# A change to a kernel

A Trainium2 kernel in raw Bass. Each change is traced through the code before it is run; then its result is given, and at the end why.

## The inputs

From the reference program:

~~~python
D_MODEL = 1024
BATCH = 1
SEQ = 256
DEPTH = 1
N_META = 16
N_HEADS = 16
N_KV_HEADS = 4
HEAD_DIM = 64
Q_PER_KV = N_HEADS // N_KV_HEADS
Q_DIM = N_HEADS * HEAD_DIM
KV_DIM = N_KV_HEADS * HEAD_DIM
WINDOW = 128
ATT_BLOCK = 128
N_BUCKETS = 32
MAX_DISTANCE = 128
SSM_EXPAND = 2
D_INNER = SSM_EXPAND * D_MODEL
SSM_HEAD_DIM = 64
N_SSM_HEADS = D_INNER // SSM_HEAD_DIM
N_GROUPS = 4
HEADS_PER_GROUP = N_SSM_HEADS // N_GROUPS
D_STATE = 128
CONV_WIDTH = 4
CONV_DIM = D_INNER + 2 * N_GROUPS * D_STATE
CHUNK = 128
DT_MIN = 0.001
DT_MAX = 0.1
N_EXPERTS = 32
TOP_K = 4
D_FF = D_MODEL
SWIGLU_ALPHA = 1.702
SWIGLU_LIMIT = 7.0
MOE_BLOCK = 256
N_BRANCHES = 2
EPS = 1e-5
IN_SIZES = (Q_DIM, KV_DIM, KV_DIM, D_INNER, CONV_DIM, N_SSM_HEADS, N_BRANCHES * D_MODEL)
IN_DIM = sum(IN_SIZES)
kernel_name = "hybrid_swa_ssd_moe_block"
_drawn_inputs = setup_inputs
def setup_inputs(seed: int = 0) -> dict:
    key = jax.random.key(seed)
    ks = jax.random.split(key, 24)
    def nrm(k, shape, scale):
        return jax.random.normal(k, shape, jnp.float32) * scale
    def gain(k, shape):
        return 1.0 + nrm(k, shape, 0.02)
    dt0 = jnp.exp(jax.random.uniform(ks[8], (DEPTH, N_SSM_HEADS), jnp.float32)
                  * (math.log(DT_MAX) - math.log(DT_MIN)) + math.log(DT_MIN))
    return {
        "x": nrm(ks[0], (BATCH, SEQ, D_MODEL), 1.0),
        "meta_tokens": nrm(ks[1], (N_META, D_MODEL), 1.0),
        "rel_bias": nrm(ks[2], (N_BUCKETS, N_HEADS), 0.5),
        "norm_mix_g": gain(ks[3], (DEPTH, D_MODEL)),
        "w_in": nrm(ks[4], (DEPTH, D_MODEL, IN_DIM), D_MODEL ** -0.5),
        "attn_sinks": nrm(ks[5], (DEPTH, N_HEADS), 0.5),
        "conv_w": nrm(ks[6], (DEPTH, CONV_WIDTH, CONV_DIM), CONV_WIDTH ** -0.5),
        "conv_b": nrm(ks[7], (DEPTH, CONV_DIM), 0.01),
        "dt_bias": dt0 + jnp.log(-jnp.expm1(-dt0)),
        "a_log": jnp.log(jax.random.uniform(ks[9], (DEPTH, N_SSM_HEADS), jnp.float32, 1.0, 16.0)),
        "d_skip": gain(ks[10], (DEPTH, N_SSM_HEADS)),
        "ssm_norm_g": gain(ks[11], (DEPTH, D_INNER)),
        "w_attn_br": nrm(ks[12], (DEPTH, Q_DIM, D_MODEL), Q_DIM ** -0.5),
        "w_ssm_br": nrm(ks[13], (DEPTH, D_INNER, D_MODEL), D_INNER ** -0.5),
        "w_out": nrm(ks[14], (DEPTH, D_MODEL, D_MODEL), D_MODEL ** -0.5),
        "norm_ffn_g": gain(ks[15], (DEPTH, D_MODEL)),
        "w_router": nrm(ks[16], (DEPTH, D_MODEL, N_EXPERTS), D_MODEL ** -0.5),
        "b_router": nrm(ks[17], (DEPTH, N_EXPERTS), 0.01),
        "w_exp_in": nrm(ks[18], (DEPTH, N_EXPERTS, D_MODEL, 2 * D_FF), D_MODEL ** -0.5),
        "b_exp_in": nrm(ks[19], (DEPTH, N_EXPERTS, 2 * D_FF), 0.01),
        "w_exp_out": nrm(ks[20], (DEPTH, N_EXPERTS, D_FF, D_MODEL), D_FF ** -0.5),
        "b_exp_out": nrm(ks[21], (DEPTH, N_EXPERTS, D_MODEL), 0.01),
        "norm_final_g": gain(ks[22], (D_MODEL,)),
    }
def setup_inputs(seed=0):
    import zlib
    import numpy as np
    out = dict(_drawn_inputs(seed))
    spreads = {}
    factors = {'attn_sinks': 8.0, 'b_exp_in': 8.0, 'b_exp_out': 8.0, 'norm_final_g': 2.83}
    for name, (base, spread) in spreads.items():
        noise = np.random.default_rng([zlib.crc32(name.encode()), seed]).standard_normal(out[name].shape)
        drawn = base * np.exp(spread * noise) if base else spread * noise
        out[name] = jnp.asarray(drawn.astype(out[name].dtype))
    for name, factor in factors.items():
        out[name] = (out[name] * factor).astype(out[name].dtype)
    return out
~~~

## The kernel

This version passes the check below. Parts that the changes do not touch are left out, as marked.

~~~python
import math
from contextlib import ExitStack
import numpy as np
import concourse.bass as bass
from concourse import mybir
F32 = mybir.dt.float32
BF16 = mybir.dt.bfloat16
U32 = mybir.dt.uint32
I32 = mybir.dt.int32
ALU = mybir.AluOpType
ACT = mybir.ActivationFunctionType
AX = mybir.AxisListType.X
P = 128
D = 1024
KT = D // P
META = 16
SEQ = 256
NT = META + SEQ
BLK = 128
HEADS, KV, HD = 16, 4, 64
NB, MAXD, WINDOW = 32, 128, 128
DI = 2048
SH = 32
# ... lines 24 to 27 left out
E = 32
FF = 1024
CAP = 64
PASSES = SEQ // CAP
EPS = 1e-5
# ... lines 33 to 39 left out
SLOTS = 12
SLOT = 2048
FSLOTS = 7
PARTS = 6
BUF = 2 * SLOT
NEG = -1e30
VL = 400
LK = NT + META + BLK
def distance_one_hots():
# ... lines 49 to 56 left out
    oh = np.zeros((NB + 1, 2, VL), np.float32)
# ... lines 58 to 61 left out
    def __init__(self, eng, sem, base=0):
        self.eng, self.sem, self.base, self.n = eng, sem, base, 0
    def link(self, ins):
        self.n += 1
        ins.then_inc(self.sem, 1)
        self.eng.wait_ge(self.sem, self.base + self.n)
def hybrid_layer(nc, x, meta, rel, g_mix, w_in, sinks, conv_w, conv_b, dt_bias, a_log, d_skip, g_ssm,
                 w_att, w_ssm, w_out, g_ffn, w_rt, b_rt, w1, b1, w2, b2, g_fin, c_sq, c_oh, out):
    ctx = ExitStack()
    with ctx:
        def sb(name, shape, dt=F32):
            return ctx.enter_context(nc.sbuf_tensor(name, shape, dt))
        def sem(name):
            return ctx.enter_context(nc.semaphore(name))
        ring = sb("ring", [P, SLOTS, SLOT])
        squares = sb("squares", [P, 5, P])
        ident, tri_le, tri_gt, ones, iota2 = (squares[:, i, :] for i in range(5))
        wdt = sb("wdt", [P, KT, SH])
        wrt = sb("wrt", [P, KT, E])
        rows = sb("rows", [P, 2, P])
        cols = sb("cols", [P, 152])
        col_cw, col_cb = cols[:, 0:96], cols[:, 96:120]
        col_gmix, col_gffn, col_gssm = cols[:, 120:128], cols[:, 128:136], cols[:, 136:152]
        dtb, alog, dskip, brt = (sb(n, [P, 32]) for n in ("dtb", "alog", "dskip", "brt"))
        sink_nat, sink_p = sb("sink_nat", [P, HEADS]), sb("sink_p", [P, HEADS])
        half_neg = sb("half_neg", [P, 8])
        ssq, rstd = sb("ssq", [P, 8]), sb("rstd", [P, 8])
        dts = sb("dts", [P, 7, 96])
# ... lines 90 to 93 left out
        arena = sb("arena", [P, 25408])
        def at(off, *shape, dt=F32):
            n = int(np.prod(shape))
            words = n if dt != BF16 else n // 2
            v = arena[:, off:off + words]
            if dt != F32:
                v = v.bitcast(dt)
            if len(shape) == 1:
                return v
            names = "abcd"[:len(shape)]
            return v.rearrange(f"p ({' '.join(names)}) -> p {' '.join(names)}",
                               **{names[i]: shape[i] for i in range(len(shape))})
# ... lines 106 to 110 left out
        R = 11520
# ... lines 112 to 137 left out
        sq_scratch = at(R + 12544, 512)
        yT = at(S0, 16, SEQ)
        mT = at(0, KT, SEQ)
# ... lines 141 to 158 stand in the diff
        SM = R + 13312
        gsel = at(SM, 2, CAP, dt=BF16)
        bsel = at(SM + 64, CAP, dt=BF16)
        pos = at(SM + 96, 2, 40)
        wtok = at(SM + 176, 2, 40)
        ident3 = at(SM + 256, 40)
        ofl = at(SM + 296, 8)
# ... lines 166 to 177 stand in the diff
        bias_rows = nc.dram_tensor("bias_rows", (HEADS, 2, VL), F32, kind="Internal").ap()
        slot_loaded = [sem(f"slot_loaded{i}") for i in range(SLOTS)]
        slot_used = sem("slot_used")
        even_loaded = [sem(f"even_loaded{i}") for i in range(PARTS)]
        odd_loaded = [sem(f"odd_loaded{i}") for i in DOUBLED]
        x_in, const_in, vec_in, row_in, rel_in = (sem(n) for n in ("x_in", "const_in", "vec_in", "row_in", "rel_in"))
        toep_out, toep_in, xres_in, b1_in, b1_spread, b2_in, gfin_in, out_done = (sem(n) for n in (
            "toep_out", "toep_in", "xres_in", "b1_in", "b1_spread", "b2_in", "gfin_in", "out_done"))
        dve_chain, act_chain = sem("dve_chain"), sem("act_chain")
        zeros_set, sq_done, ssq_ready, rstd_ready, un_ready, acc_final, tail_chain = (sem(n) for n in (
            "zeros_set", "sq_done", "ssq_ready", "rstd_ready", "un_ready", "acc_final", "tail_chain"))
        tile_ready, tile_saved = sem("tile_ready"), sem("tile_saved")
        rows_T, cols_saved, tab_ready, avec_ready, avec_saved = (sem(n) for n in (
            "rows_T", "cols_saved", "tab_ready", "avec_ready", "avec_saved"))
        a_ready, cum_ready, decay_ready, alog_exp, nabs_ready, dt_exp = (sem(n) for n in (
            "a_ready", "cum_ready", "decay_ready", "alog_exp", "nabs_ready", "dt_exp"))
        qk_ready, logit_done, max_ready, exp_ready, p_ready, pt_ready, ptm_saved, ptb_saved, pv_ready, ya_saved = (
            sem(n) for n in ("qk_ready", "logit_done", "max_ready", "exp_ready", "p_ready", "pt_ready",
                             "ptm_saved", "ptb_saved", "pv_ready", "ya_saved"))
        conv_ready, csig_ready, xs_ready, tr_ready, tr_saved, xdec0_ready, st0_ready, st0_saved, z_ready, z_saved = (
            sem(n) for n in ("conv_ready", "csig_ready", "xs_ready", "tr_ready", "tr_saved", "xdec0_ready",
                             "st0_ready", "st0_saved", "z_ready", "z_saved"))
        au_ready, seg_ready, e_ready, m_ready, y_ready, y_done, yn_ready = (sem(n) for n in (
# ... lines 201 to 209 stand in the diff
                             "esig_ready", "hs_ready", "hT_ready", "hT_saved"))
        b_ready, gw_ready, ye_saved, last_sc_ready, fin_ready = (sem(n) for n in (
            "b_ready", "gw_ready", "ye_saved", "last_sc_ready", "fin_ready"))
        def cols_of(w, c0, kt=KT, k0=0, n=256):
            return w[k0 * P:(k0 + kt) * P, c0:c0 + n].rearrange("(k p) c -> p k c", p=P)
        def slot_view(s, *shape):
            names = "abc"[:len(shape)]
            return ring[:, s, 0:int(np.prod(shape))].rearrange(
                f"p ({' '.join(names)}) -> p {' '.join(names)}", **{names[i]: shape[i] for i in range(len(shape))})
        chunks = []
        def add(*parts):
# ... lines 221 to 226 left out
        for j in range(2):
            for r in range(0, 4, 2):
                parts = []
# ... lines 230 to 241 left out
        def att_branch_chunk(dp):
            parts = []
# ... lines 244 to 247 left out
            return add(*parts)
        ca = [att_branch_chunk(dp) for dp in range(2)]
        cs = []
        for dp in range(4):
            if dp >= 2:
                ca.append(att_branch_chunk(dp))
# ... lines 254 to 265 stand in the diff
        T_X = 23
        T_Y = T_X + 24
        T_END = T_Y + 16
# ... lines 269 to 274 left out
        released = [None] * FRONT
        released[ck], released[cvv] = (tile_ready, T_K + 2), (tile_ready, T_V + 3)
        for i, n in enumerate(cq):
            released[n] = (tile_ready, T_Q[2 * i + 1] + 1)
        for i, n in enumerate(cx):
            released[n] = (tile_ready, T_X + 2 * i + 2)
        for i, pair in enumerate(cz):
            for n in pair:
                released[n] = (z_ready, 2 * i + 2)
        for dp in range(4):
            for n in cg[dp]:
# ... lines 286 to 293 stand in the diff
            return bank[4 if it else 7]
        GATE_FIRST = 5
        gate_before = [int(t in (1, 4, 6)) for t in range(8)]
# ... lines 297 to 302 left out
        def expert_arrived(eng, i, t, pair, odd):
            _, loaded = expert_buf(i, odd)
            eng.wait_ge(loaded, (pair if i in DOUBLED else t) * 16 + 16)
        w1_v = w1.rearrange("e (s p k) c -> e s p (k c)", p=P, k=2)
        w2_v = w2.rearrange("e (h p r) n -> e h p (r n)", p=P, r=4)
        def expert_sources(e, ahead=0):
            one = bass.ds(e, 1)
            src = [w1_v[ahead:][one, s].rearrange("e p f -> p (e f)") for s in range(4)]
            src += [w2_v[ahead:][one, h].rearrange("e p f -> p (e f)") for h in range(2)]
            return src
        G_PASS, EXP = E + 2, E + 1
        block = ctx.enter_context(nc.Block())
        @block.sync
        def _(sp):
            sp.dma_start(xin[:, 1:3, :], x.rearrange("(c p) d -> p c d", p=P)).then_inc(x_in, 16)
            sp.dma_start(xin[0:META, 0, :], meta).then_inc(x_in, 16)
            sp.wait_ge(row_in, 5 * 16)
            def fetch(i, src, odd):
                dst, loaded = expert_buf(i, odd)
                if i >= 4:
                    dst = dst.rearrange("p (c f) -> p c f", c=2)
                sp.dma_start(dst, src).then_inc(loaded, 16)
            sources = expert_sources(0), expert_sources(1)
            for n, parts in enumerate(chunks):
                if n == ca[0] + FSLOTS + 1:
                    sp.wait_ge(y_done, 8)
                    for i in range(2):
                        fetch(i, sources[0][i], 0)
# ... lines 331 to 351 stand in the diff
                    fetch(i, sources[i], odd)
            def single(sources, odd, used):
                for i in range(DOUBLED.stop, PARTS):
                    sp.wait_ge(slot_used, used + (i + 1))
                    fetch(i, sources[i], odd)
            def step(e, odd, used):
                sources, following = expert_sources(e), expert_sources(e, 1)
                doubled(following, 1 - odd, used)
                single(sources, odd, used)
            def last_two(used):
                single(expert_sources(E - 2), 0, used)
                sources = expert_sources(E - 1)
# ... lines 364 to 374 left out
            with sp.If(more):
# ... lines 376 to 383 left out
                sp.wait_ge(slot_used, PASSES * E * PARTS - PARTS + 1)
            sp.wait_ge(slot_used, E * PARTS - PARTS + 1)
            sp.dma_start(gfin, bass.AP(g_fin.tensor, 0, [[0, P], [1, D]])).then_inc(gfin_in, 16)
            for c in range(2):
                sp.wait_ge(fin_ready, c + 1)
                sp.dma_start(out[c * P:(c + 1) * P, :], fin[:, c, :]).then_inc(out_done, 16)
            sp.wait_ge(out_done, 32)
        @block.gpsimd
# ... lines 392 to 398 stand in the diff
                pool.tensor_tensor(rstd[:, a:b], ssq[:, a:b], half_neg[:, a:b],
                                   ALU.pow).then_inc(rstd_ready, 1)
            rsqrt(0)
            for dst, src, n in ((dtb, dt_bias, SH), (alog, a_log, SH), (dskip, d_skip, SH), (brt, b_rt, E),
                                (sink_nat, sinks, HEADS)):
                pool.dma_start(dst[:, :], bass.AP(src.tensor, 0, [[0, P], [1, n]])).then_inc(vec_in, 16)
            pool.dma_start(wdt[:, :, :], cols_of(w_in, COL_DT, n=SH)).then_inc(vec_in, 16)
            pool.dma_start(wrt[:, :, :].rearrange("p (s k) e -> p s k e", k=2), w_rt.rearrange("(s p k) e -> p s k e", p=P, k=2)).then_inc(vec_in, 16)
# ... lines 407 to 412 left out
            with nc.allow_non_contiguous_dma(reason="short runs of the bias"):
                pool.dma_start(toep[:, :, 0:META], toeplitz(0, 0, META)).then_inc(toep_in, 16)
                pool.dma_start(toep[:, :, META:NT], toeplitz(META, 1, SEQ)).then_inc(toep_in, 16)
                pool.dma_start(toep[:, :, NT:NT + META], toeplitz(BLK, 0, META)).then_inc(toep_in, 16)
                pool.dma_start(toep[:, :, NT + META:LK], toeplitz(BLK + META, 1, BLK)).then_inc(toep_in, 16)
            for n in range(1, 7):
                rsqrt(n)
                if n == 2:
                    pool.wait_ge(y_done, 8)
                    pool.dma_start(xres, x.rearrange("(c p) d -> p c d", p=P)).then_inc(xres_in, 16)
                    pool.wait_ge(tile_ready, T_END)
                    pool.dma_start(b1raw[0:E, :], b1).then_inc(b1_in, 16)
# ... lines 425 to 432 stand in the diff
                        pool.dma_start(ysb[CAP * half:CAP * half + E, :], b2[:, 512 * half:512 * half + 512]).then_inc(b2_in, 16)
        @block.scalar
        def _(act):
# ... lines 436 to 438 left out
            act.dma_start(rows[0:96, 0, :], conv_w.rearrange("w (i c) -> (w i) c", c=P)).then_inc(row_in, 16)
            act.dma_start(rows[96:120, 0, :], conv_b.rearrange("(i c) -> i c", c=P)).then_inc(row_in, 16)
            act.dma_start(rows[0:8, 1, :], g_mix.rearrange("(i c) -> i c", c=P)).then_inc(row_in, 16)
            act.dma_start(gffn4[0:4, :], g_ffn.rearrange("(s c) -> s c", s=4)).then_inc(row_in, 16)
            act.dma_start(rows[8:24, 1, :], g_ssm.rearrange("(i c) -> i c", c=P)).then_inc(row_in, 16)
            def squared(ins, val):
                ins.then_inc(sq_done, 1)
                act.wait_ge(sq_done, val)
            act.wait_ge(x_in, 32)
            act.wait_ge(zeros_set, 1)
            for c, r in ((0, META), (1, P), (2, P)):
                squared(sc.activation(uT.rearrange("p k n -> p (k n)")[0:r, 0:D], xin[0:r, c, :], ACT.Square,
                                      accum_out=ssq[0:r, c:c + 1]), c + 1)
# ... lines 452 to 464 left out
            def saved(ins):
# ... lines 466 to 488 left out
            def att_exp(t):
                act.wait_ge(max_ready, t + 1)
                for half in range(2):
                    for n, (a, b) in enumerate(((0, NT), (NT, LK))):
                        ch.link(sc.activation(logit[:, t % 2, half, a:b], logit[:, t % 2, half, a:b], ACT.Exp,
                                              bias=stats[:, 1, 2 * half + n:2 * half + n + 1],
                                              accum_out=stats[:, 3, 2 * half + n:2 * half + n + 1]))
# ... lines 496 to 582 left out
            for it in range(8):
# ... lines 584 to 588 left out
                squared(sc.activation(sq_scratch, zy[:, c, 512 * g:512 * g + 512], ACT.Square,
                                      accum_out=ssq[:, it:it + 1]), 3 + it + 1)
            for i in range(16):
# ... lines 592 to 616 stand in the diff
            def expert(t):
                for half in range(2):
                    act.wait_ge(glu_ready, t * 2 + half + 1)
                    sc.activation(sig[:, half, :], glu[:, half, :], ACT.Sigmoid, scale=ALPHA).then_inc(esig_ready, 1)
                s2_save(t + 1)
                for half in range(2):
                    act.wait_ge(hT_ready, t * 2 + half + 1)
                    sc.activation(hT[:, half, :, :], bank[4 + half][:, 0:256].rearrange("p (b n) -> p b n", b=2),
                                  ACT.Copy).then_inc(hT_saved, 1)
                act.wait_ge(slot_used, t * PARTS + PARTS)
                sc.activation(ysb, bank[6][:, :], ACT.Copy).then_inc(ye_saved, 1)
            act.wait_ge(s2_ready, 1)
            sc.activation(s2[:, 0:P], bank[6][:, 0:P], ACT.Copy).then_inc(ye_saved, 1)
            sc.activation(s2[:, P:SEQ], bank[6][:, P:SEQ], ACT.Copy).then_inc(s2_saved, 1)
# ... lines 631 to 635 left out
                with act.Fori(E, PASSES * E) as t:
                    expert(t)
# ... lines 638 to 644 stand in the diff
            ch = Chain(dve, dve_chain)
            def done(ins, s, val):
                ins.then_inc(s, 1)
                dve.wait_ge(s, val)
            ch.link(v.memset(half_neg[:, :], -0.5))
            ch.link(v.memset(ssq[:, :], 1.0))
# ... lines 651 to 808 left out
            def ssd_post(it):
# ... lines 810 to 815 left out
                for i in range(2):
                    for j in range(2):
                        src = bank[2 + j][:, :].rearrange("p (q i o d) -> p q i o d", q=2, i=2, o=2)[:, :, i, i, :]
# ... lines 819 to 831 left out
            for it in range(8):
# ... lines 833 to 838 left out
                    group_scale(0)
                if it == 5:
# ... lines 841 to 846 stand in the diff
                    dve.wait_ge(b1_in, 16)
                    ch.link(v.tensor_copy(b1all[0:E, :], b1raw[0:E, :]))
                    ch.link(v.tensor_tensor(b1raw[0:E, :], b1raw[0:E, :], b1all[0:E, :], ALU.subtract))
                    ch.link(v.tensor_copy(b1mid[0:E, :], b1raw[0:E, :]))
                    ch.link(v.tensor_tensor(b1raw[0:E, :], b1raw[0:E, :], b1mid[0:E, :], ALU.subtract))
                    done(v.tensor_copy(b1lo[0:E, :], b1raw[0:E, :]), b1_ready, 1)
# ... lines 853 to 912 stand in the diff
                ins.then_inc(g_ready, 1)
            def bias_row(col):
                v.tensor_copy(bsel[0:3 * E, :], ident3[0:3 * E, bass.ds(col, 1)].to_broadcast([3 * E, CAP])).then_inc(b_ready, 1)
# ... lines 916 to 921 left out
            def usel_save(n):
                dve.wait_ge(gat_ready, n + 1)
                v.tensor_tensor(usel, bank[7][:, :].rearrange("p (k s) -> p k s", k=KT),
                                col_gffn.unsqueeze(2).to_broadcast([P, KT, CAP]), ALU.mult).then_inc(usel_ready, 1)
            def expert(t, e, b):
                for half in range(2):
# ... lines 928 to 932 left out
                    done(v.tensor_scalar(glu[:, half, :], hv[:, :, 0], LIMIT, None, ALU.min), glu_ready, t * 2 + half + 1)
                    ch.link(v.tensor_scalar(lin[:, half, :], hv[:, :, 1], -LIMIT, LIMIT, ALU.max, ALU.min))
                    ch.link(v.scalar_tensor_tensor(lin[:, half, :], lin[:, half, :], 1.0, glu[:, half, :], ALU.add, ALU.mult))
                    dve.wait_ge(esig_ready, t * 2 + half + 1)
                    v.tensor_tensor(hsw[:, half, :], lin[:, half, :], sig[:, half, :], ALU.mult).then_inc(hs_ready, 1)
                usel_save(t + b + 1)
# ... lines 939 to 946 stand in the diff
                    w2x = gwt.rearrange("p c (h s) -> p c h s", h=2)[:, :, :, 0:E]
# ... lines 948 to 954 stand in the diff
            first_of_pass(None)
            base = ch.n
# ... lines 957 to 962 left out
            with dve.If(more):
                after = ch.n
                EXTRA = 1
                with dve.Fori(0, PASSES - 1) as b:
                    ch.base, ch.n = b * (EXTRA + E * PER) + after, 0
                    dve.wait_ge(gw_ready, b * EXP + (EXP + 1))
# ... lines 969 to 975 left out
                        expert(b * E + e + E, e, b + 1)
            tail = Chain(dve, tail_chain)
# ... lines 978 to 984 stand in the diff
                for n in range(2):
                    ins = v.scalar_tensor_tensor(fin[:, c, 512 * n:512 * n + 512], bank[2 * c + n][:, :], rstd[:, 4 + c:5 + c],
# ... lines 987 to 989 left out
        def _(pe):
            tn = nc.tensor
            def mm(o, lhsT, rhs, first, last):
                return tn.matmul(o, lhsT, rhs, start=first, stop=last, skip_group_check=True)
# ... lines 994 to 1117 left out
            def conv_transposes(i):
# ... lines 1119 to 1124 left out
                src = bT[:, i, :] if i < 4 else xs[:, i % 3, :]
# ... lines 1126 to 1216 left out
            for i in range(16):
# ... lines 1218 to 1221 left out
                for c in range(2):
                    ins = tn.transpose(b[:, P * c:P * c + P], zy[:, c, P * i:P * i + P], ident)
                ready(ins)
                if i in (3, 7):
                    branch(1, (i // 4,))
            for j in range(2, 12):
# ... lines 1228 to 1276 stand in the diff
                    for part in range(3):
                        for c in range(2):
                            ins = mm(bank[7][:, CAP * k:CAP * k + CAP], upart[:, part, c, P * k:P * k + P],
                                     gsel[:, c, :], part == 0 and c == 0, part == 2 and c == 1)
                ins.then_inc(gat_ready, 1)
# ... lines 1282 to 1294 left out
            def expert(t, b, pair, odd):
# ... lines 1296 to 1300 left out
                pe.wait_ge(usel_ready, t + b + 1)
                for i in range(4):
                    expert_arrived(pe, i, t, pair, odd)
                    w = expert_buf(i, odd)[0].rearrange("p (k h m c r) -> p k h m c r", k=2, h=2, c=2, r=4)
                    for half in range(2):
                        for kk in range(2):
                            k = 2 * i + kk
                            for c in range(2):
                                ins = mm(bank[4 + half][64 * c:64 * c + 64, :], usel[:, k, :], w[:, kk, half, :, c, :],
                                         False, k == KT - 1)
                        if i == 3 and half == 0:
                            ins.then_inc(hid_ready, 1)
# ... lines 1313 to 1318 stand in the diff
                    pe.wait_ge(hs_ready, t * 2 + half + 1)
                    for q in range(2):
                        ins = tn.transpose(bank[4 + half][:, P * q:P * q + P], hsw[:, half, q::2], ident)
                    ins.then_inc(hT_ready, 1)
                pe.wait_ge(s2_saved, t + 2)
                for half in range(2):
# ... lines 1325 to 1327 left out
                    for c in range(2):
                        for q in range(2):
                            for n in range(2):
                                ins = mm(bank[6][64 * n:64 * n + 64, :], hT[:, half, q, 64 * c:64 * c + 64],
# ... lines 1332 to 1340 stand in the diff
                for odd in range(2):
                    expert(pair * 2 + odd, 0, pair, odd)
            more = pe.value_load(ofl[0:1, 0:1].bitcast(I32), min_val=0, max_val=1)
            with pe.If(more):
                with pe.Fori(0, PASSES - 1) as b:
                    gather(b * G_PASS + G_PASS)
# ... lines 1347 to 1385 left out
~~~

## The check

Each version is built for the chip and then run in the instruction-level simulator with its race detector on. The run must end, and the outputs must be finite and agree with the reference within bounds. A version can fail by a data race, a semaphore race, a deadlock, NaN or inf, wrong values, a read of memory that it has not written, or a refusal by the build. The simulator fills memory that was never written with NaN and refuses most reads of bytes that still belong to an earlier tile.

## Change 1, to the kernel above

~~~diff
--- before.py
+++ after.py
@@ -141,18 +141,20 @@
         gsig = ring[:, SLOTS - 2:SLOTS, :].rearrange("p s (a b) -> p (s a) b", b=512)
         gmul = at(R + 12288, 2, 512)
         gffn4 = at(2176, 256)
-        acc = xres = ures = at(4224, 2, D)
-        un = at(R + 4096, 2, D)
-        u2T = at(2176, KT, SEQ)
+        acc = xres = at(4224, 2, D)
+        squared_out = at(R + 4096, 512)
+        u2T = at(R + 12288, KT, P)
         upart = at(R + 10240, 3, 2, D, dt=BF16)
         b1raw = at(R + 10240, 2 * FF)
         b1all = at(10496, 2 * FF, dt=BF16)
         b1mid, b1lo = at(R + 4096, 2 * FF, dt=BF16), at(R + 5120, 2 * FF, dt=BF16)
-        ysb = at(4224, 512)
-        rt = at(4736, 16, 64)
-        glu, sig = at(4736, 2, 256), at(5248, 2, 256)
-        s2 = at(5760, SEQ)
-        gwt = at(6016, 2, P)
+        ysb = at(R + 5632, 512)
+        glu, sig = at(4736, 2, 256), at(4224, 2, 256)
+        s2 = wdt[:, :, :].rearrange("p k h -> p (k h)")
+        gwt = rows[:, :, :]
+        router_words = dts[:, :, :].rearrange("p a b -> p (a b)")
+        lg, mk, left, off, expl = (router_words[:, 64 * i:64 * i + 64].rearrange("p (c e) -> p c e", c=2) for i in range(5))
+        gsel0 = router_words[:, 320:448].rearrange("p (c n) -> p c n", c=2)
         usel = at(R + 4096, KT, CAP)
         hT = at(R + 4608, 2, 2, P)
         lin = hsw = at(R + 5120, 2, 256)
@@ -166,12 +168,10 @@
         maskb = at(SM + 304, 2, E, dt=BF16)
         tri_lt_b, ones_b = at(SM + 336, P, dt=BF16), at(SM + 400, P, dt=BF16)
         topv, negm, wsum = at(SM + 464, 2, 8), at(SM + 480, 2, 1), at(SM + 484, 2, 1)
-        topi = at(SM + 488, 2, 8).bitcast(U32)
-        topf, tope = at(SM + 504, 2, 8), at(SM + 520, 2, 8)
         def ring_pair(j):
             return ring[:, 2 * j:2 * j + 2, :].rearrange("p s w -> p (s w)")
         even_bufs = [at(6400, BUF), ring_pair(4), at(R, BUF), at(R + 6144, BUF), ring_pair(1), ring_pair(5)]
-        odd_bufs = [ring_pair(0), ring_pair(2), ring_pair(3), at(0, BUF)]
+        odd_bufs = [ring_pair(3), ring_pair(2), ring_pair(0), at(0, BUF)]
         DOUBLED = range(len(odd_bufs))
         gfin, fin = odd_bufs[0][:, 0:D], odd_bufs[0][:, D:3 * D].rearrange("p (c d) -> p c d", c=2)
         bank = [ctx.enter_context(nc.psum_tensor(f"bank{i}", [P, 512], F32)) for i in range(8)]
@@ -201,9 +201,10 @@
             "au_ready", "seg_ready", "e_ready", "m_ready", "y_ready", "y_done", "yn_ready"))
         gate_ready, gate_saved, branch_used, gsig_ready, m_done, h_ready, h_done = (sem(n) for n in (
             "gate_ready", "gate_saved", "branch_used", "gsig_ready", "m_done", "h_ready", "h_done"))
-        u2_ready, u2_saved, lg_ready, b2_cleared, topexp_in, topexp_ready, mask_ready, rank_ready, up_done, resid_done = (
-            sem(n) for n in ("u2_ready", "u2_saved", "lg_ready", "b2_cleared", "topexp_in", "topexp_ready", "mask_ready", "rank_ready", "up_done", "resid_done",
-                             ))
+        u2_ready, u2_saved, u2_last_saved, lg_ready, b2_cleared, topexp_in, topexp_ready, mask_ready, rank_ready, u_ready = (
+            sem(n) for n in ("u2_ready", "u2_saved", "u2_last_saved", "lg_ready", "b2_cleared", "topexp_in", "topexp_ready",
+                             "mask_ready", "rank_ready", "u_ready"))
+        wo_half, gat_half, usel_half = sem("wo_half"), sem("gat_half"), sem("usel_half")
         b1_ready, flag_ready, hid_ready = sem("b1_ready"), sem("flag_ready"), sem("hid_ready")
         g_ready, gat_ready, s2_ready, s2_saved, usel_ready, glu_ready, esig_ready, hs_ready, hT_ready, hT_saved = (
             sem(n) for n in ("g_ready", "gat_ready", "s2_ready", "s2_saved", "usel_ready", "glu_ready",
@@ -254,12 +255,15 @@
             cs.append([add((K8, cols_of(w_ssm, 256 * dp, k0=k0))) for k0 in (0, 8)])
         co = [add((lambda s: slot_view(s, 2, 1024), cols_of(w_out, 0, kt=2, k0=2 * i, n=1024))) for i in range(4)]
         FRONT = len(chunks)
-        loaded_at, seen = [], [0] * SLOTS
+        slot_of = [n % FSLOTS for n in range(FRONT - 4)] + [4, 5, 0, 1]
+        loaded_at, seen, before, held = [], [0] * SLOTS, [], [None] * SLOTS
         for n, parts in enumerate(chunks):
-            seen[n % FSLOTS] += 16 * len(parts)
-            loaded_at.append(seen[n % FSLOTS])
+            seen[slot_of[n]] += 16 * len(parts)
+            loaded_at.append(seen[slot_of[n]])
+            before.append(held[slot_of[n]])
+            held[slot_of[n]] = n
         def arrived(eng, n):
-            eng.wait_ge(slot_loaded[n % FSLOTS], loaded_at[n])
+            eng.wait_ge(slot_loaded[slot_of[n]], loaded_at[n])
         T_U, T_K, T_V = 0, 8, 10
         T_DT, T_DTT = 17, 19
         T_Q = [13, 14, 15, 16, 18, 20, 21, 22]
@@ -286,8 +290,6 @@
                 released[n] = (gate_ready, 2 * dp + 2)
             for bi, n in enumerate((ca[dp], *cs[dp])):
                 released[n] = (branch_used, branch_order.index((dp, bi)) + 1)
-        for n in co:
-            released[n] = (h_ready, 2)
         def z_bank(it):
             return bank[5 if it else 3]
         def cb_bank(it):
@@ -331,21 +333,24 @@
                 if n == co[0]:
                     sp.wait_ge(tile_ready, T_END)
                     fetch(2, sources[0][2], 0)
+                if n == co[2]:
+                    sp.wait_ge(*released[held[FSLOTS - 1]])
+                    fetch(0, sources[1][0], 1)
                 if n >= FSLOTS:
-                    sp.wait_ge(*released[n - FSLOTS])
+                    sp.wait_ge(*released[before[n]])
                 for dst, src in parts:
-                    sp.dma_start(dst(n % FSLOTS), src).then_inc(slot_loaded[n % FSLOTS], 16)
+                    sp.dma_start(dst(slot_of[n]), src).then_inc(slot_loaded[slot_of[n]], 16)
             def first_experts():
                 sp.wait_ge(branch_used, 12)
                 fetch(3, sources[0][3], 0)
                 fetch(4, sources[0][4], 0)
                 sp.wait_ge(m_done, 8)
                 fetch(5, sources[0][5], 0)
-                sp.wait_ge(h_ready, 2)
-                for i in range(3):
+                sp.wait_ge(wo_half, 1)
+                fetch(1, sources[1][1], 1)
+                sp.wait_ge(h_ready, 3)
+                for i in range(2, 4):
                     fetch(i, sources[1][i], 1)
-                sp.wait_ge(lg_ready, 1)
-                fetch(3, sources[1][3], 1)
             def doubled(sources, odd, used):
                 for i in DOUBLED:
                     sp.wait_ge(slot_used, used + (i + 1))
@@ -392,7 +397,7 @@
         def _(pool):
             pool.dma_start(ohs[0:NB + 1, :, :], c_oh).then_inc(rel_in, 16)
             pool.dma_start(tab[0:NB, 0, :], rel).then_inc(rel_in, 16)
-            norms = ((0, 3), (0, 4), (4, 8), (0, 1), (1, 2), (4, 5), (5, 6))
+            norms = ((0, 3), (0, 4), (4, 8), (4, 5), (5, 6), (4, 5), (5, 6))
             def rsqrt(n):
                 pool.wait_ge(ssq_ready, n + 1)
                 a, b = norms[n]
@@ -425,8 +430,8 @@
                     pool.wait_ge(b1_ready, 1)
                     pool.dma_start(b1all[E:2 * E, :], b1mid[0:E, :]).then_inc(b1_spread, 16)
                     pool.dma_start(b1all[2 * E:3 * E, :], b1lo[0:E, :]).then_inc(b1_spread, 16)
-                if n == 3:
-                    pool.wait_ge(up_done, 1)
+                if n == 4:
+                    pool.wait_ge(b1_spread, 32)
                     pool.memset(ysb, 0.0).then_inc(b2_cleared, 1)
                     pool.wait_ge(b2_cleared, 1)
                     for half in range(2):
@@ -592,25 +597,36 @@
                 act.wait_ge(tile_ready, T_Y + i + 1)
                 saved(sc.activation(yT[:, i, :], bank[4 + i % 4][:, 0:SEQ], ACT.Copy,
                                     scale=col_gssm[:, i:i + 1]))
-            for c in range(2):
-                act.wait_ge(h_done, 2 * c + 2)
-                act.wait_ge(b1_spread, 32)
-                squared(sc.activation(un[:, c, :], acc[:, c, :], ACT.Square, accum_out=ssq[:, c:c + 1]), 11 + c + 1)
-                for k in range(KT):
-                    if k % 4 == 0:
-                        act.wait_ge(u2_ready, 2 * c + k // 4 + 1)
-                    ins = sc.activation(u2T[:, k, P * c:P * c + P], bank[4 + 2 * c + k // 4][:, P * (k % 4):P * (k % 4) + P],
+            def h_square(c, n):
+                act.wait_ge(h_done, n + 1 if c == 0 else 3 + 2 * n)
+                squared(sc.activation(squared_out, acc[:, c, 512 * n:512 * n + 512], ACT.Square,
+                                      accum_out=ssq[:, 2 * c + n:2 * c + n + 1]), 11 + 2 * c + n + 1)
+            def u2_save(group, c, ks):
+                act.wait_ge(u2_ready, group)
+                for k in ks:
+                    ins = sc.activation(u2T[:, k, :], bank[4 + 2 * c + k // 4][:, P * (k % 4):P * (k % 4) + P],
                                         ACT.Copy, scale=col_gffn[:, k:k + 1])
-                    if k % 4 == 3:
-                        ins.then_inc(u2_saved, 1)
+                ins.then_inc(u2_saved, 1)
+            def u_norm(c):
+                act.wait_ge(u2_ready, 2 if c == 0 else 5)
+                act.wait_ge(rstd_ready, 4 + c)
+                sc.activation(acc[:, c, :], acc[:, c, :], ACT.Copy, scale=rstd[:, 4 + c:5 + c]).then_inc(u_ready, 1)
+            act.wait_ge(b1_spread, 32)
+            h_square(0, 0)
+            h_square(0, 1)
+            u2_save(1, 0, range(4))
+            u2_save(2, 0, range(4, 8))
+            h_square(1, 0)
+            u_norm(0)
+            act.wait_ge(lg_ready, 1)
+            u2_save(3, 1, range(4))
+            h_square(1, 1)
+            u2_save(4, 1, (4, 5))
+            u_norm(1)
             act.wait_ge(topexp_in, 1)
             for c in range(2):
-                ins = sc.activation(tope[:, c, 0:4], topv[:, c, 0:4], ACT.Exp, bias=negm[:, c, :],
-                                    accum_out=wsum[:, c, :])
-                if c:
-                    ins.then_inc(topexp_ready, 1)
-                else:
-                    ch.link(ins)
+                ins = sc.activation(expl[:, c, :], lg[:, c, :], ACT.Exp, bias=negm[:, c, :])
+            ins.then_inc(topexp_ready, 1)
             def s2_save(n):
                 act.wait_ge(s2_ready, n + 1)
                 sc.activation(s2, bank[6][:, 0:SEQ], ACT.Copy).then_inc(s2_saved, 1)
@@ -638,7 +654,7 @@
             for i in range(4):
                 act.wait_ge(last_sc_ready, i + 1)
                 squared(sc.activation(glu.rearrange("p a b -> p (a b)"), bank[i][:, :], ACT.Square,
-                                      accum_out=ssq[:, i:i + 1]), 13 + i + 1)
+                                      accum_out=ssq[:, i:i + 1]), 15 + i + 1)
         @block.vector
         def _(dve):
             v = nc.vector
@@ -841,6 +857,13 @@
                     group_norm(0)
             group_scale(1)
             group_norm(1)
+            ch.link(v.tensor_tensor(tri_lt_b, tri_le, ident, ALU.subtract))
+            ch.link(v.tensor_copy(ones_b, ones))
+            ch.link(v.memset(pos, -1.0))
+            ch.link(v.memset(wtok, 0.0))
+            ch.link(v.memset(ident3, 0.0))
+            for i in range(3):
+                ch.link(v.tensor_copy(ident3[E * i:E * i + E, 0:E], ident[E * i:E * i + E, E * i:E * i + E]))
             dve.wait_ge(gsig_ready, 8)
             for d in range(8):
                 if d == 6:
@@ -853,60 +876,52 @@
                 dve.wait_ge(branch_used, branch_done(d // 2))
                 ch.link(v.tensor_tensor(gmul[:, d % 2, :], gsig[:, d, :], bank[d % 4][:, :], ALU.mult))
                 done(v.tensor_tensor(mT[:, d, :], gmul[:, d % 2, 0:256], gmul[:, d % 2, 256:512], ALU.add), m_done, d + 1)
-            dve.wait_ge(xres_in, 16)
+            def h_save(c, s0, s1, count):
+                n = s0 // 2
+                done(v.tensor_copy(acc[:, c, :].rearrange("p (s k q) -> p s q k", s=4, k=2)[:, s0:s1, :, :],
+                                   bank[2 * c + n][:, 256 * (s0 % 2):256 * (s0 % 2) + 256 * (s1 - s0)].rearrange(
+                                       "p (s q k) -> p s q k", s=s1 - s0, k=2)), h_done, count)
+            def h_scale(c):
+                dve.wait_ge(sq_done, 11 + 2 * c + 2)
+                ch.link(v.tensor_tensor(ssq[:, 4 + c:5 + c], ssq[:, 2 * c:2 * c + 1], ssq[:, 2 * c + 1:2 * c + 2], ALU.add))
+                done(v.tensor_scalar(ssq[:, 4 + c:5 + c], ssq[:, 4 + c:5 + c], 1.0 / D, EPS, ALU.mult, ALU.add), ssq_ready, 4 + c)
+            def choose(c):
+                dve.wait_ge(lg_ready, c + 1)
+                dve.wait_ge(rstd_ready, 4 + c)
+                ch.link(v.scalar_tensor_tensor(lg[:, c, :], bank[4 + 2 * c][:, 0:E], rstd[:, 4 + c:5 + c], brt[:, :],
+                                               ALU.mult, ALU.add))
+                ch.link(v.max(topv[:, c, :], lg[:, c, :]))
+                ch.link(v.tensor_scalar(negm[:, c, :], topv[:, c, 0:1], -1.0, None, ALU.mult))
+                ch.link(v.memset(topv[:, c, 4:8], 3e38))
+                ch.link(v.match_replace(left[:, c, :], topv[:, c, :], lg[:, c, :], -3e38))
+                done(v.tensor_tensor(maskb[:, c, :], lg[:, c, :], left[:, c, :], ALU.not_equal), mask_ready, c + 1)
+                ch.link(v.tensor_tensor(mk[:, c, :], lg[:, c, :], left[:, c, :], ALU.not_equal))
+            dve.wait_ge(h_ready, 1)
+            h_save(0, 0, 2, 1)
+            h_save(0, 2, 4, 2)
+            h_scale(0)
+            dve.wait_ge(h_ready, 2)
+            h_save(1, 0, 2, 3)
+            dve.wait_ge(h_ready, 3)
+            h_save(1, 2, 3, 4)
+            h_save(1, 3, 4, 5)
+            h_scale(1)
+            dve.wait_ge(u2_ready, 5)
+            v.tensor_tensor(u2T[:, 6:8, :], bank[5][:, 256:512].rearrange("p (k n) -> p k n", k=2),
+                            col_gffn[:, 6:8].unsqueeze(2).to_broadcast([P, 2, P]), ALU.mult).then_inc(u2_last_saved, 1)
+            choose(0)
+            choose(1)
+            done(v.tensor_scalar(off, mk, -1000.0, 1000.0, ALU.mult, ALU.add), topexp_in, 1)
+            dve.wait_ge(rank_ready, 1)
+            ch.link(v.tensor_tensor(pos[:, :, 0:E], bank[5][:, 0:64].rearrange("p (c e) -> p c e", c=2), off, ALU.add))
             for c in range(2):
-                dve.wait_ge(h_ready, c + 1)
-                for n in range(2):
-                    done(v.tensor_tensor(acc[:, c, 512 * n:512 * n + 512], bank[2 * c + n][:, :],
-                                         xres[:, c, 512 * n:512 * n + 512], ALU.add), h_done, 2 * c + n + 1)
-                dve.wait_ge(sq_done, 12 + c)
-                done(v.tensor_scalar(ssq[:, c:c + 1], ssq[:, c:c + 1], 1.0 / D, EPS, ALU.mult, ALU.add), ssq_ready, 4 + c)
-                dve.wait_ge(rstd_ready, 4 + c)
-                dve.wait_ge(b1_spread, 32)
-                done(v.tensor_scalar(un[:, c, :].rearrange("p (s k q) -> p s q k", s=4, k=2),
-                                     acc[:, c, :].rearrange("p (s q k) -> p s q k", s=4, k=2),
-                                     rstd[:, c:c + 1], None, ALU.mult), un_ready, 4 + c)
-                ch.link(v.tensor_copy(upart[:, 0, c, :], un[:, c, :]))
-                dve.wait_ge(resid_done, c + 1)
-                ch.link(v.tensor_tensor(ures[:, c, :], un[:, c, :], upart[:, 0, c, :], ALU.subtract))
-                ch.link(v.tensor_copy(upart[:, 1, c, :], ures[:, c, :]))
-                ch.link(v.tensor_tensor(ures[:, c, :], ures[:, c, :], upart[:, 1, c, :], ALU.subtract))
-                done(v.tensor_copy(upart[:, 2, c, :], ures[:, c, :]), up_done, c + 1)
-            ch.link(v.tensor_tensor(tri_lt_b, tri_le, ident, ALU.subtract))
-            ch.link(v.tensor_copy(ones_b, ones))
-            ch.link(v.memset(pos, -1.0))
-            ch.link(v.memset(wtok, 0.0))
-            ch.link(v.memset(ident3, 0.0))
-            for i in range(3):
-                ch.link(v.tensor_copy(ident3[E * i:E * i + E, 0:E], ident[E * i:E * i + E, E * i:E * i + E]))
-            dve.wait_ge(lg_ready, 1)
-            lg, mk = rt[:, 0:2, 0:E], rt[:, 4:6, 0:E]
-            oh, woh = (rt[:, r0:r0 + 4, :].rearrange("p r q -> p (r q)").rearrange("p (c k e) -> p c k e", c=2, k=4)
-                       for r0 in (8, 12))
-            ch.link(v.tensor_tensor(lg, bank[4][:, 0:64].rearrange("p (c e) -> p c e", c=2),
-                                    brt[:, :].unsqueeze(1).to_broadcast([P, 2, E]), ALU.add))
-            for c in range(2):
-                ch.link(v.max(topv[:, c, :], lg[:, c, :]))
-                ch.link(v.max_index(topi[:, c, :], topv[:, c, :], lg[:, c, :]))
-                ch.link(v.tensor_copy(topf[:, c, :], topi[:, c, :]))
-            done(v.tensor_scalar(negm, topv[:, :, 0:1], -1.0, None, ALU.mult), topexp_in, 1)
-            for c in range(2):
-                ch.link(v.tensor_tensor(oh[:, c, :, :], iota2[:, 0:E].unsqueeze(1).to_broadcast([P, 4, E]),
-                                        topf[:, c, 0:4].unsqueeze(2).to_broadcast([P, 4, E]), ALU.is_equal))
-                ch.link(v.tensor_reduce(mk[:, c, :], oh[:, c, :, :].rearrange("p k e -> p e k"), AX, ALU.add))
-            done(v.tensor_copy(maskb, mk), mask_ready, 1)
+                ins = v.tensor_scalar(gsel0[:, c, :], iota2[:, 0:CAP], pos[:, c, 0:1], None, ALU.is_equal)
+            ins.then_inc(g_ready, 1)
             dve.wait_ge(topexp_ready, 1)
+            ch.link(v.tensor_tensor(expl, expl, mk, ALU.mult))
+            ch.link(v.tensor_reduce(wsum, expl, AX, ALU.add))
             ch.link(v.reciprocal(wsum, wsum))
-            ch.link(v.tensor_tensor(tope[:, :, 0:4], tope[:, :, 0:4], wsum.to_broadcast([P, 2, 4]), ALU.mult))
-            for c in range(2):
-                ch.link(v.tensor_tensor(woh[:, c, :, :], oh[:, c, :, :],
-                                        tope[:, c, 0:4].unsqueeze(2).to_broadcast([P, 4, E]), ALU.mult))
-                ch.link(v.tensor_reduce(wtok[:, c, 0:E], woh[:, c, :, :].rearrange("p k e -> p e k"), AX, ALU.add))
-            dve.wait_ge(rank_ready, 1)
-            ps = pos[:, :, 0:E]
-            ch.link(v.scalar_tensor_tensor(ps, bank[5][:, 0:64].rearrange("p (c e) -> p c e", c=2), 1.0, mk,
-                                           ALU.add, ALU.mult))
-            ch.link(v.tensor_scalar(ps, ps, -1.0, None, ALU.add))
+            ch.link(v.tensor_tensor(wtok[:, :, 0:E], expl, wsum.to_broadcast([P, 2, E]), ALU.mult))
             def slots_of(col):
                 for c in range(2):
                     ins = v.tensor_scalar(gsel[:, c, :], iota2[:, 0:CAP], pos[:, c, bass.ds(col, 1)], None, ALU.is_equal)
@@ -939,8 +954,14 @@
                 slots_of(e + 2)
                 bias_row(e + 1)
                 slot_weights(e + 1, t + 2)
+            def split_u(c):
+                ch.link(v.tensor_copy(upart[:, 0, c, :], acc[:, c, :]))
+                for part in range(1, 3):
+                    ch.link(v.tensor_tensor(acc[:, c, :], acc[:, c, :], upart[:, part - 1, c, :], ALU.subtract))
+                    ch.link(v.tensor_copy(upart[:, part, c, :], acc[:, c, :]))
             def first_of_pass(b):
-                slots_of(0)
+                if b is not None:
+                    slots_of(0)
                 bias_row(0)
                 if b is None:
                     ch.link(v.memset(gwt, 0.0))
@@ -948,7 +969,17 @@
                     v.tensor_copy(w2x, wtok[:, :, 0:E].unsqueeze(2).to_broadcast([P, 2, 2, E])).then_inc(gw_ready, 1)
                     ch.link(v.tensor_reduce(ofl[:, 1:2], bank[5][:, 64:96], AX, ALU.max))
                     done(v.tensor_scalar(ofl[:, 0:1].bitcast(I32), ofl[:, 1:2], float(CAP), None, ALU.is_gt), flag_ready, 1)
-                usel_save(0 if b is None else b * EXP)
+                if b is None:
+                    dve.wait_ge(gat_half, 1)
+                    done(v.tensor_tensor(usel[:, 0:4, :], bank[6][:, 0:256].rearrange("p (k s) -> p k s", k=4),
+                                            col_gffn[:, 0:4].unsqueeze(2).to_broadcast([P, 4, CAP]), ALU.mult), usel_half, 1)
+                    dve.wait_ge(gat_ready, 1)
+                    v.tensor_tensor(usel[:, 4:8, :], bank[7][:, 0:256].rearrange("p (k s) -> p k s", k=4),
+                                    col_gffn[:, 4:8].unsqueeze(2).to_broadcast([P, 4, CAP]), ALU.mult).then_inc(usel_ready, 1)
+                    for c in range(2):
+                        split_u(c)
+                else:
+                    usel_save(b * EXP)
                 slots_of(1)
                 slot_weights(0, 1 if b is None else b * E + 1)
             PER = 4
@@ -978,7 +1009,7 @@
             tail.link(v.memset(ofl[:, 2:3], 0.0))
             dve.wait_ge(gfin_in, 16)
             for c in range(2):
-                dve.wait_ge(sq_done, 13 + 2 * c + 2)
+                dve.wait_ge(sq_done, 15 + 2 * c + 2)
                 tail.link(v.tensor_tensor(ssq[:, 4 + c:5 + c], ssq[:, 2 * c:2 * c + 1], ssq[:, 2 * c + 1:2 * c + 2], ALU.add))
                 done(v.tensor_scalar(ssq[:, 4 + c:5 + c], ssq[:, 4 + c:5 + c], 1.0 / D, EPS, ALU.mult, ALU.add), ssq_ready, 6 + c)
                 dve.wait_ge(rstd_ready, 6 + c)
@@ -1228,49 +1259,71 @@
                 if branch_order[j][1]:
                     pe.wait_ge(tile_saved, T_Y + 8 * branch_order[j][1])
                 branch(j)
-            def ffn_transposes(c):
-                pe.wait_ge(un_ready, 4 + c)
-                for k in range(KT):
-                    ins = tn.transpose(bank[4 + 2 * c + k // 4][:, P * (k % 4):P * (k % 4) + P], un[:, c, P * k:P * k + P], ident)
-                    if k % 4 == 3:
-                        ins.then_inc(u2_ready, 1)
-            def router(c):
-                for k in range(KT):
-                    if k % 4 == 0:
-                        pe.wait_ge(u2_saved, 2 * c + k // 4 + 1)
-                    ins = mm(bank[4][:, E * c:E * c + E], u2T[:, k, P * c:P * c + P], wrt[:, k, :], k == 0, k == KT - 1)
+            def w_out_part(c, i, ns):
+                wo = slot_view(slot_of[co[i]], 2, 1024)
+                for n in ns:
+                    for k in range(2):
+                        ins = mm(bank[2 * c + n][:, :], mT[:, 2 * i + k, BLK * c:BLK * c + BLK],
+                                 wo[:, k, 512 * n:512 * n + 512], False, i == 3 and k == 1)
                 return ins
             def residual(c):
-                pe.wait_ge(h_done, 2 * c + 2)
                 for n in range(2):
-                    ins = mm(bank[2 * c + n][:, :], ident, acc[:, c, 512 * n:512 * n + 512], True, True)
-                ins.then_inc(resid_done, 1)
+                    pe.wait_ge(m_done, 5 + 2 * c + n)
+                    mm(bank[2 * c + n][:, :], ident, xres[:, c, 512 * n:512 * n + 512], True, False)
+            def ffn_transposes(c, ks, saved):
+                pe.wait_ge(h_done, saved)
+                for k in ks:
+                    b = bank[5 if c and k >= 6 else 4 + 2 * c + k // 4]
+                    ins = tn.transpose(b[:, P * (k % 4):P * (k % 4) + P], acc[:, c, P * k:P * k + P], ident)
+                ins.then_inc(u2_ready, 1)
+            def router(c, ks):
+                for k in ks:
+                    ins = mm(bank[4 + 2 * c][:, 0:E], u2T[:, k, :], wrt[:, k, :], k == 0, k == KT - 1)
+                return ins
+            pe.wait_ge(xres_in, 16)
             for c in range(2):
-                for i in range(4):
+                residual(c)
+                for i in range(2):
                     arrived(pe, co[i])
-                    if c == 0:
-                        pe.wait_ge(m_done, max(6, 2 * i + 2))
-                    wo = slot_view(co[i] % FSLOTS, 2, 1024)
-                    for k in range(2):
-                        for n in range(2):
-                            ins = mm(bank[2 * c + n][:, :], mT[:, 2 * i + k, BLK * c:BLK * c + BLK],
-                                     wo[:, k, 512 * n:512 * n + 512], i == 0 and k == 0, i == 3 and k == 1)
-                    if i == 3:
-                        ins.then_inc(h_ready, 1)
-                    if c and i == 1:
-                        ffn_transposes(0)
-                    if c and i == 2:
-                        router(0)
-                        residual(0)
-            residual(1)
-            ffn_transposes(1)
-            router(1).then_inc(lg_ready, 1)
-            pe.wait_ge(mask_ready, 1)
+                    ins = w_out_part(c, i, range(2))
+            ins.then_inc(wo_half, 1)
+            pe.wait_ge(m_done, 8)
+            for i in range(2, 4):
+                arrived(pe, co[i])
+                ins = w_out_part(0, i, range(2))
+            ins.then_inc(h_ready, 1)
+            w_out_part(1, 2, (0,))
+            ffn_transposes(0, range(4), 1)
+            ffn_transposes(0, range(4, 8), 2)
+            w_out_part(1, 3, (0,)).then_inc(h_ready, 1)
+            w_out_part(1, 2, (1,))
+            pe.wait_ge(u2_saved, 2)
+            router(0, range(KT)).then_inc(lg_ready, 1)
+            ffn_transposes(1, range(4), 3)
+            w_out_part(1, 3, (1,)).then_inc(h_ready, 1)
+            pe.wait_ge(u2_saved, 3)
+            router(1, range(4))
+            ffn_transposes(1, (4, 5), 4)
+            ffn_transposes(1, (6, 7), 5)
+            pe.wait_ge(u2_saved, 4)
+            router(1, (4, 5))
+            pe.wait_ge(u2_last_saved, 1)
+            router(1, (6, 7)).then_inc(lg_ready, 1)
+            pe.wait_ge(mask_ready, 2)
             mm(bank[5][:, 0:E], tri_lt_b, maskb[:, 0, :], True, True)
             mm(bank[5][:, E:2 * E], ones_b, maskb[:, 0, :], True, False)
             mm(bank[5][:, E:2 * E], tri_lt_b, maskb[:, 1, :], False, True)
             mm(bank[5][:, 2 * E:3 * E], ones_b, maskb[:, 0, :], True, False)
             mm(bank[5][:, 2 * E:3 * E], ones_b, maskb[:, 1, :], False, True).then_inc(rank_ready, 1)
+            def gather_first():
+                pe.wait_ge(u_ready, 2)
+                pe.wait_ge(g_ready, 1)
+                for k in range(KT):
+                    for c in range(2):
+                        ins = mm(bank[6 + k // 4][:, CAP * (k % 4):CAP * (k % 4) + CAP], acc[:, c, P * k:P * k + P], gsel0[:, c, :], c == 0, c == 1)
+                    if k == 3:
+                        ins.then_inc(gat_half, 1)
+                ins.then_inc(gat_ready, 1)
             def gather(n):
                 pe.wait_ge(g_ready, n + 1)
                 for k in range(KT):
@@ -1313,6 +1366,7 @@
                     ins.then_inc(slot_used, 1)
                 gather_wait = t * 1 + b * 2 + 1
                 gather(gather_wait)
+                pe.wait_ge(b2_in, 32)
                 scatter(t)
                 weight_transposes(t + b + 1)
                 for half in range(2):
@@ -1332,9 +1386,9 @@
                                          w[:, c, q, 512 * n:512 * n + 512],
                                          half == 0 and c == 0 and q == 0, half == 1 and c == 1 and q == 1)
                     ins.then_inc(slot_used, 1)
-            gather(0)
+            gather_first()
+            pe.wait_ge(usel_half, 1)
             weight_transposes(0)
-            pe.wait_ge(b2_in, 32)
             pe.wait_ge(b1_spread, 32)
             pe.wait_ge(flag_ready, 1)
             with pe.Fori(0, E // 2) as pair:
~~~

### Trace

1. Hunks in order.
- Arena: `un`, `ures`, `rt`, `topi`, `topf`, `tope` go. `u2T` moves to R+12288, `ysb` to R+5632. `glu`/`sig` lie over `acc`. `s2` is `wdt`, `gwt` is `rows`, and the router words and `gsel0` are `dts`.
- `odd_bufs` 0 and 2 swap ring pairs.
- Semaphores: `u2_last_saved`, `u_ready`, `wo_half`, `gat_half`, `usel_half` are new; `up_done`, `resid_done` go.
- Chunks: `slot_of`, `before`, `held`; the w_out chunks sit in slots 4, 5, 0, 1.
- sp: odd fetches move. pool: norm ranges change, the `ysb` clear moves to n == 4.
- act: half-row squares, `u2_save`, `u_norm`, exp over all logits.
- DVE: early constants, `h_save`, `h_scale`, `choose`, `split_u`.
- PE: the residual goes first, w_out is split, the router is interleaved, `gather_first` is new, the `b2_in` wait moves.

2. Arena words, R = 11520. `acc` is 4224..6272, `squared_out` 15616..16128, `usel` the same 512 words, `hT` 16128..16640, `lin` 16640..17152, `ysb` 17152..17664. `even_bufs[3]` starts at 17664, so `ysb` fits. `u2T` is 23808..24832 and ends at SM. `upart` is 21760..24832, its part 2 exactly over `u2T`. The router words use 448 of the 672 in `dts`; `wdt` and `rows` hold 256 each, as `s2` and `gwt` need.

3. Ring slots. Can w_out overwrite a live chunk? `sp.wait_ge(*released[before[n]])` names the last holder of the slot, and every chunk before `co` has a release. Odd 0 goes to slots 6 and 7 after `released[held[FSLOTS - 1]]`. Slot 7 carries no chunk; its aliases are left out, though sp has by then passed `y_done` 8 and `T_END`. Odd 1 (slots 4, 5) waits `wo_half`, incremented after both c have read co[0] and co[1]. Odd 2 (slots 0, 1) and odd 3 (words 0..4096, over `mT`) wait `h_ready` 3, on the last w_out matmul. Matmuls complete in program order by the Trainium skill's TensorE page, so these cover all earlier reads.

4. Residual in PSUM. `residual` writes bank 2c+n with start after `m_done` 5+2c+n. DVE's d = 4+2c+n reads bank d%4 = 2c+n, so d = 4..7 free banks 0..3 exactly. w_out then adds with `False`. No later start touches banks 0..3 in the printed lines, so the banks retain h for the scatter. This replaces the old identity matmul.

5. `acc` and `xres` share bytes. DVE no longer waits `xres_in`; PE does, and `h_ready` 1 comes after both residuals, so the first `h_save` follows both the DMA and PE's reads. The permutation sends s = 0, 1 to columns 0..512, s = 2 to 512..768, s = 3 to 768..1024. Transposes of k 0-3, 4-7 wait `h_done` 1, 2 for c = 0; k 0-3, (4,5), (6,7) wait 3, 4, 5 for c = 1. All match.

6. Counts. Squares: 11 earlier, then 12, 13, 14, 15, then 16..19. DVE waits 13 and 15, the tail 17 and 19. `h_square(1, n)` waits 3 and 5. `ssq_ready` is 4, 5, 6, 7 against pool n = 3..6 over (4,5), (5,6), (4,5), (5,6). `choose` and `u_norm` wait `rstd_ready` 4 and 5. All agree.

7. A cycle? PE issues h_ready 1, transposes c = 0 (needing h_done 1, 2), then h_ready 2. DVE's `h_scale(0)` in between needs sq_done 13, which act reaches from h_done 2. PE needs u2_saved 2, which act does before `h_square(1, 0)`. PE's lg_ready 1 precedes the h_done 3 transposes. Act's lg_ready 1 wait then passes, and u2_ready 3 needs only h_done 3. After h_ready 3, DVE gives 4 and 5; act does `h_square(1,1)`, so sq_done 15 arrives. u2_ready 5 needs u2_saved 3 and h_done 5. lg_ready 2 needs u2_saved 4 and u2_last_saved, both given before DVE reaches `choose(1)`. No cycle.

8. `u2T` is now single. Act's c = 1 write of k 0-3 follows `act.wait_ge(lg_ready, 1)`, after router(0)'s reads. DVE's write of k 6-7 follows u2_ready 5, later on PE than router(0) and than u2_saved 2, which covers act's earlier write. `gmul` on the same words ended before m_done 8.

9. Banks. The (6,7) transposes go to bank 5 columns 256..512, after act's bank 5 reads (u2_saved 2). DVE reads them while PE works in bank 6, and PE returns to bank 5 only after mask_ready 2. Router(1) starts in bank 6 after u2_saved 3; the interleaved transposes hit banks 7 and 5, so its written bits survive. `gather_first` reaches bank 6 after g_ready 1, past `choose(1)`'s read. `pe.wait_ge(usel_half, 1)` separates `weight_transposes(0)` from DVE's bank 6 read, and bank 7's read precedes g_ready 2.

10. `acc` in place. `u_norm(c)` waits u2_ready 2 or 5, after the transposes; act's own squares are closed by `squared`. `gather_first` waits u_ready 2. `split_u` alters `acc` only after gat_ready 1. `glu` and `sig` overwrite `acc` after the linked `split_u`, and gather(1) waits g_ready 2 from `slots_of(1)`, after `upart` is complete.

11. `ysb`. Pool waits `b1_spread` 32 before clearing `b1lo`'s words; act waits the same before `squared_out` over `b1mid`. The b2 wait moved into `expert`, directly before `scatter(t)`, ahead of the first read of `ysb` as b2; later trips pass at 32.

12. Values. Logits are rstd times the raw product plus `brt`, which equals normalising first. `topv[4:8]` = 3e38 matches nothing, so `left` differs in four places. `off` is 0 or 1000; an unchosen expert's pos is at least 1000, outside 256 tokens' slots. exp is taken relative to the maximum, masked, summed, divided: the same softmax. `tensor_reduce` into `wsum` keeps a trailing 1, the form `ofl[:, 1:2]` already uses. In later passes `first_of_pass` still has no links, so EXTRA = 1 holds as far as printed.

13. Early memsets at SM follow `group_norm(1)`. Could an SSM buffer still live there? The left-out layout lines would tell; printed neighbours end at or before 24832. New operands keep one PSUM input per DVE instruction, and pool touches SBUF only.

14. No fault follows from the printed lines. The riskiest access is the normalisation of `acc` in place while two other engines use it; `act.wait_ge(u2_ready, 2 if c == 0 else 5)` and `pe.wait_ge(u_ready, 2)` close it. What remains are unseen aliases of slot 7 and SM. The forecast is a pass.

Verdict before the run: it passes the check (chance of passing: 80 in 100).

### Result

The version passed the check. It also gave the right result on a Trainium2 chip.

## Why change 1 passed

A near version failed with a data race:

~~~text
RaceCondition: Single-core race (core 0)
WRITE(arena) without proper synchronization with prior op WRITE(arena) which is Pool instruction #29, but this WRITE is only synchronized with Pool instructions through #28.
Prior Instruction I-617 :  PL Memset wait:S[lg_ready]>=2 out=[dt.float32@arena_set+23808:[[25408, 128], [1, 512]]] mode=Const constant=0  update:S[b2_cleared]++1
Current Instruction I-2519 : DVE TensorCopy wait:S[dve_chain]>=322 out=[dt.bfloat16@arena_set+47616:[[50816, 128], [1, 1024]]] in=[dt.float32@arena_set+4224:[[25408, 128], [1, 1024]]]  update:S[dve_chain]++1
~~~

From that version to this one:

~~~diff
--- before.py
+++ after.py
@@ -149,6 +149,6 @@
         b1all = at(10496, 2 * FF, dt=BF16)
         b1mid, b1lo = at(R + 4096, 2 * FF, dt=BF16), at(R + 5120, 2 * FF, dt=BF16)
-        ysb, glu = at(R + 12288, 512), at(R + 12800, 2, 256)
-        sig = at(4224, 2, 256)
+        ysb = at(R + 5632, 512)
+        glu, sig = at(4736, 2, 256), at(4224, 2, 256)
         s2 = wdt[:, :, :].rearrange("p k h -> p (k h)")
         gwt = rows[:, :, :]
@@ -432,5 +432,5 @@
                     pool.dma_start(b1all[2 * E:3 * E, :], b1lo[0:E, :]).then_inc(b1_spread, 16)
                 if n == 4:
-                    pool.wait_ge(lg_ready, 2)
+                    pool.wait_ge(b1_spread, 32)
                     pool.memset(ysb, 0.0).then_inc(b2_cleared, 1)
                     pool.wait_ge(b2_cleared, 1)
~~~

The change could most easily have broken at the bias buffer, which Pool clears and fills while DVE splits `acc` into `upart`. With R = 11520, `ysb = at(R + 5632, 512)` is words 17152 to 17664. That is the second half of `b1lo` (16640 to 17664), above `lin` (ending 17152) and below `even_bufs[3]` (starting 17664). `pool.wait_ge(b1_spread, 32)` holds the memset until the DMAs have finished reading `b1lo`. `pe.wait_ge(b2_in, 32)` holds `scatter(t)` until the bias has landed.

The near version put `ysb` at R + 12288, words 23808 to 24320. These are exactly the words of `upart[:, 2, 0, :]`: the message's bf16 offset 47616 is word 23808, 1024 elements long. Its memset waited only for `lg_ready` 2, which covers the router's reads of `u2T` there. The DVE copy in `split_u` was synchronised with Pool through #28, and the memset is #29. No printed DVE line waits for `b2_cleared`.

The message states the rule: two writes to the same bytes need an order. Disjoint words supply the safety here. A wait alone would likely not have saved the near placement, since `ysb` and `upart` are both needed during the expert loop (not run).

The trace in hindsight. Step 2 decided it by placing `ysb` at 17152..17664, apart from `upart` at 21760..24832; step 11 closed the reuse of `b1lo` with the `b1_spread` wait. Step 14 named the in-place `acc` as riskiest, whereas the near run broke at `ysb`.

Step 7 is false in "both given before DVE reaches `choose(1)`": `u2_saved` 4 comes from act, and nothing orders it before that entry. `choose(1)` waits for `lg_ready` 2, which needs it, and act's save does not depend on `choose(1)`, so there is still no cycle.

Step 13 and the slot 7 doubt in step 3 rested on left-out layout lines; the pass settles both for the checker, and the chip gave the right result.

To carry over. When a change moves a scratch buffer in a hand-laid arena, convert every overlapping view to the same words and check each writer against every other writer and reader of them, on its own engine too, for disjoint words or a wait or an explicit drain. A wait that covers one tenant of the words, as `lg_ready` did for `u2T`, does not cover the next.
